# A change to a kernel

A Trainium2 kernel in raw Bass. Each change is traced through the code before it is run; then its result is given, and at the end why.

## The inputs

From the reference program:

~~~python
D_MODEL = 1024
BATCH = 1
SEQ = 512
DEPTH = 1
DEC_BATCH = 1
DEC_SEQ = 512
PAST_LEN = 128
D_POOL = 512
POOL_WINDOWS = (2, 4, 8, 16)
N_POOL_GROUPS = len(POOL_WINDOWS)
POOL_GROUP = D_POOL // N_POOL_GROUPS
D_HYENA = 512
HYENA_ORDER = 2
SHORT_CONV = 3
FILTER_EMB = 33
FILTER_HIDDEN = 64
DECAY_TARGET = 1e-2
FAST_DECAY_PCT = 0.3
SLOW_DECAY_PCT = 1.5
N_BRANCH = 2
D_IN = D_POOL + (HYENA_ORDER + 1) * D_HYENA + N_BRANCH * D_MODEL
PEER_HEADS = 8
PEER_NKEYS = 128
PEER_EXPERTS = PEER_NKEYS * PEER_NKEYS
PEER_DQ = 256
PEER_DHALF = PEER_DQ // 2
PEER_TOPK = 16
TOKEN_BLOCK = 128
EPS = 1e-6
kernel_name = "pool_hyena_peer_gated_encoder"
_drawn_inputs = setup_inputs
def setup_inputs(seed: int = 0) -> dict:
    key = jax.random.key(seed)
    ks = jax.random.split(key, 26)
    f32 = jnp.float32
    nrm = lambda k, shape, scale: jax.random.normal(k, shape, f32) * scale
    L_ = DEPTH
    return {
        "x_prompt": nrm(ks[0], (BATCH, SEQ, D_MODEL), 1.0),
        "x_sample": nrm(ks[1], (DEC_BATCH, DEC_SEQ, D_MODEL), 1.0),
        "norm1_g": 1.0 + nrm(ks[2], (L_, D_MODEL), 0.05),
        "w_in": nrm(ks[3], (L_, D_MODEL, D_IN), D_MODEL ** -0.5),
        "pool_w": nrm(ks[4], (L_, N_POOL_GROUPS, POOL_GROUP, POOL_GROUP), POOL_GROUP ** -0.5),
        "pool_scale": 1.0 + nrm(ks[5], (L_, D_POOL), 0.1),
        "conv_w": nrm(ks[6], (L_, SHORT_CONV, (HYENA_ORDER + 1) * D_HYENA), SHORT_CONV ** -0.5),
        "conv_b": nrm(ks[7], (L_, (HYENA_ORDER + 1) * D_HYENA), 0.01),
        "filt_w1": nrm(ks[8], (L_, FILTER_EMB, FILTER_HIDDEN), FILTER_EMB ** -0.5),
        "filt_b1": nrm(ks[9], (L_, FILTER_HIDDEN), 0.1),
        "filt_f1": 1.0 + nrm(ks[10], (L_, FILTER_HIDDEN), 0.1),
        "filt_w2": nrm(ks[11], (L_, FILTER_HIDDEN, FILTER_HIDDEN), FILTER_HIDDEN ** -0.5),
        "filt_b2": nrm(ks[12], (L_, FILTER_HIDDEN), 0.1),
        "filt_f2": 1.0 + nrm(ks[13], (L_, FILTER_HIDDEN), 0.1),
        "filt_w3": nrm(ks[14], (L_, FILTER_HIDDEN, 2 * D_HYENA), 0.04 * FILTER_HIDDEN ** -0.5),
        "hyena_bias": nrm(ks[15], (L_, D_HYENA), 1.0),
        "w_pool_out": nrm(ks[16], (L_, D_POOL, D_MODEL), D_POOL ** -0.5),
        "w_hyena_out": nrm(ks[17], (L_, D_HYENA, D_MODEL), D_HYENA ** -0.5),
        "w_o": nrm(ks[18], (L_, D_MODEL, D_MODEL), D_MODEL ** -0.5),
        "norm2_g": 1.0 + nrm(ks[19], (L_, D_MODEL), 0.05),
        "peer_wq": nrm(ks[20], (L_, D_MODEL, PEER_HEADS * PEER_DQ), D_MODEL ** -0.5),
        "peer_keys": nrm(ks[21], (L_, PEER_HEADS, 2, PEER_NKEYS, PEER_DHALF), PEER_DHALF ** -0.5),
        "peer_u": nrm(ks[22], (L_, PEER_EXPERTS, D_MODEL), D_MODEL ** -0.5),
        "peer_v": nrm(ks[23], (L_, PEER_EXPERTS, D_MODEL), PEER_TOPK ** -0.5),
        "normf_g": 1.0 + nrm(ks[24], (D_MODEL,), 0.05),
    }
def setup_inputs(seed=0):
    import zlib
    import numpy as np
    out = dict(_drawn_inputs(seed))
    spreads = {}
    factors = {'conv_b': 4.427, 'filt_b1': 3.514, 'filt_f1': 5.539, 'filt_b2': 3.551, 'filt_f2': 6.09}
    for name, (base, spread) in spreads.items():
        noise = np.random.default_rng([zlib.crc32(name.encode()), seed]).standard_normal(out[name].shape)
        drawn = base * np.exp(spread * noise) if base else spread * noise
        out[name] = __import__('jax').numpy.asarray(drawn.astype(out[name].dtype))
    for name, factor in factors.items():
        out[name] = (out[name] * factor).astype(out[name].dtype)
    return out
~~~

## The kernel

This version passes the check below. Parts that the changes do not touch are left out, as marked.

~~~python
from contextlib import ExitStack
import concourse.bass as bass
import numpy as np
from concourse import mybir
F32 = mybir.dt.float32
F32R = mybir.dt.float32r
U32 = mybir.dt.uint32
ALU = mybir.AluOpType
ACT = mybir.ActivationFunctionType
X = mybir.AxisListType.X
P = 128
D = 1024
# ... lines 13 to 44 left out
class Mem:
# ... lines 46 to 55 left out
    def release(self):
# ... lines 57 to 61 left out
        while self.held:
# ... lines 63 to 69 left out
NG, ND = len(GATHERED), len(DENSE)
# ... lines 71 to 161 left out
def in_turn(*parts):
    parts = list(parts)
    while parts:
# ... lines 165 to 182 left out
class Walk:
# ... lines 184 to 187 left out
    def upto(self, now):
        while self.at is not None and self.at <= now:
# ... lines 190 to 207 left out
class Pre:
# ... lines 209 to 211 left out
    def __init__(self, m, dram, tag, seq, split, units, banks, ring, small, given=None):
        self.dram, self.tag, self.seq, self.split, self.units = dram, tag, seq, split, units
# ... lines 214 to 265 left out
        self.at_w = {u: i for i, u in enumerate(self.weights)}
        self.lows_of = [i for i, (kind, _) in enumerate(self.weights) if kind in split]
    def share(self, order):
        self.bank_of, self.before, self.guest, taken = [], [], {}, []
        last = [(-1, None, None)] * len(self.banks)
        for at, (reader, guest, held) in enumerate(order):
# ... lines 272 to 318 left out
        before = self.before[self.job[kind, n] + u]
        if before is not None:
            pe.wait_ge(*before)
    def sync(self, sp):
# ... lines 323 to 330 left out
        for kind, n in self.units:
# ... lines 332 to 346 left out
            if (kind, n) == ("z", 2 * CT - 1) or kind in ("f", "i"):
                while ci < {"z": 4, "f": n + 5, "i": len(self.consts)}[kind]:
# ... lines 349 to 402 left out
    def first_loads(self, sp):
# ... lines 404 to 407 left out
        for r, tile in enumerate((X1_T, V_T, X1_T + 1)):
# ... lines 409 to 430 left out
    def tensor(self, pe):
        S = self.small
        pe.wait_ge(S.here, S.ALL)
        for kind, n in self.units:
# ... lines 435 to 470 left out
            elif kind == "i":
                for u in range(CT):
                    self.free(pe, kind, n, u)
                for e, k in enumerate(DFT_ORDER):
# ... lines 475 to 530 left out
        S = self.small
# ... lines 532 to 637 left out
        S = self.small
# ... lines 639 to 749 left out
    def pool(self, dve, s, j):
# ... lines 751 to 753 left out
        while width < w:
# ... lines 755 to 764 left out
    def lows(self, pool):
        for i, wi in enumerate(self.lows_of):
# ... lines 767 to 773 left out
        self.dram, self.cols, self.banks = dram, cols, banks
# ... lines 775 to 896 left out
        arena, exact = m.sb("arena0", [P, 90 * KB]), m.sb("exact0", [P, 64 * KB], F32R)
# ... lines 898 to 973 left out
            for unit in units:
                next(pre, None)
                if unit == ("t1", 2 * LT - 1):
                    flt.sin(act, 1)
        @block.vector
        def _(dve):
            s = Steps(dve, steps)
            r = [Steps(dve, sem) for sem in steps_r]
            def route(i):
                dve.wait_ge(p.s_read, 2 * i + 2)
                for _ in in_turn(*(route_head(rooms[n], R.ranked[n], dve, r[n], p.sc[i % 2][:, GATHERED[n]], i) for n in range(2))):
                    pass
                dve.sem_inc(p.routed_here, 1)
            flt.argument(dve, s, 0)
            pre = p.vector(dve)
            next(pre)
            next(pre)
            for unit in units:
                if unit == ("o", 0):
                    dve.wait_ge(flt.kf_out, 16)
                next(pre, None)
                kind, n = unit
                if unit == ("t1", 2 * LT - 1):
                    flt.argument(dve, s, 1)
                for t in TAPS.get(unit, ()):
                    flt.decayed(dve, t)
                if unit == ("z", 5):
                    flt.even_odd(dve)
                for t in SPEC.get(unit, ()):
                    flt.keep_spec(dve, s, t)
                if kind == "s" and n % 2:
                    route(n // 2)
def beat_of(tick, lag, rows):
    if tick < lag:
        return int(tick)
    if tick < lag + 2 * (rows - lag):
        return int(lag + (tick - lag) / 2)
    return int(rows + tick - lag - 2 * (rows - lag))
def tick_of(n, lag, rows):
    return min(n, lag) + 2 * max(0, min(n, rows) - lag) + max(0, n - rows)
def second_and_experts(nc, dram, R, small, handed, out):
    NU, NV, NSC, NW, NO = 6, 7, 4, 3, 6
    Q, GJ = 4, 4
    ROWS = NG * P
    LAG = P + 6
    BEATS = ROWS + LAG
    TICKS = 2 * ROWS
    CHUNKS = TD // 8
    BLOCKS = TD // 32
    GROUPS = P // GJ
    JOBS = 2 * ND
    SOFT = tuple(range(TT))
    HERE = (4, 5)
    US = 1.5
    units = units_of(True)
    probe = Pre.span(units, ())
    LAST = beat_of(probe / US, LAG, ROWS)
    TURNED = beat_of(sum(Pre.span([u], ()) for u in units if u[0] not in ("q", "s")) / US, LAG, ROWS)
    EARLY = CHUNKS // ND * 2
    ROUTED = ((2, 112, 2), (3, 150, 2), (6, LAST + 50, 1), (7, 420, 1))
    CHOSEN = {1: (40, 1), 4: (LAST + 1, 4), 5: (LAST + 8, 2)}
    RANKED_AT = (2, 51, 149, 187, LAST + 4, LAST + 13, LAST + 124, 494)
    GATED_AT = (8, 58, 152, 191, LAST + 6, LAST + 20, LAST + 130, 502)
    GAP = 14
    DOT_AT = [n if n < 2 * P else max(n, 2 * P + GAP + 3 * (n - 2 * P) // 4) for n in range(ROWS)]
    assert 191 < LAST and LAST + 13 < 2 * P + GAP and LAST + 12 < P * 2 + 7 and LAST + 128 < 3 * P
    CHUNK_AT = [GATED_AT[2] + 3 + 3 * c for c in range(EARLY // 2)]
    CHUNK_AT += [CHUNK_AT[-1] + 3 + 3 * c for c in range(EARLY // 2)]
    CHUNK_AT += [max(CHUNK_AT[-1] + 3, GATED_AT[4]) + 3 + c + c // 2 for c in range(EARLY // 2)]
    BY_ACT = [c for c in range(CHUNKS) if c < EARLY or c % 2 == 0]
    BY_DVE = [c for c in range(CHUNKS) if c not in BY_ACT]
    ON_STAGE = [0 if k < 8 else k % 2 for k in range(BLOCKS)]
    FIRST = LAG + 2 * (CHUNK_AT[-1] + 6 - LAG)
    PACE = (TICKS - 16 - FIRST) / (P + 4.0)
    at_step = lambda k: beat_of(FIRST + PACE * k, LAG, ROWS)
    PRODUCT_AT = [at_step(j) for j in range(P)]
    JOB_AT = [at_step(GJ * (q // JOBS + 1) + (0.4, 0.8, 1.4, 1.8, 2.4, 2.8)[q % JOBS]) for q in range(GROUPS * JOBS)]
    WEIGHT_AT = [at_step(j + 0.6) for j in range(P)]
    GELU_AT = [at_step(j + 0.4) for j in range(P)]
    SUM_AT = [at_step(GJ * (q // JOBS + 1) + (0.9, 1.3, 1.9, 2.3, 2.9, 3.3)[q % JOBS]) for q in range(GROUPS * JOBS)]
# ... lines 1054 to 1061 stand in the diff
        u_row = [m.sb(f"u_row{b}", [P, D]) for b in range(NU)]
        v_all = m.sb("v_rows", [P, NV, D])
        v_row = [v_all[:, b] for b in range(NV)]
        xb = [m.sb(f"x_tile{b}", [P, D]) for b in range(2)]
        prod = [m.sb(f"prod{b}", [P, D]) for b in range(2)]
        rooms = [Room(prod[n]) for n in range(2)]
        ident = small.ident
        sc = [m.sb(f"sc{b}", [P, 2, NK]) for b in range(NSC)]
        key = m.sb("key", [P, 2, P])
        row_f, row_u = m.sb("row_f", [P, P]), [m.sb(f"row_u{b}", [P, P], U32) for b in range(2)]
        row_t = [m.sb(f"row_t{b}", [P, P], U32) for b in range(3)]
        lead = m.sb("lead", [P, H, TOPK])
        gate = [m.sb(f"gate{b}", [P, H, TOPK]) for b in range(2)]
        gate_d = m.sb("gate_d", [P, H, TOPK])
        gate_sum = m.sb("gate_sum", [P, H])
        dots = [m.sb(f"dots{b}", [P, P]) for b in range(2)]
        act_e = m.sb("act_e", [P, P])
        diag = m.sb("diag", [P, Q, 32 * 32])
        ss = m.sb("e_ss", [P, TT])
        sel_t = [m.sb(f"sel_t{b}", [P, 2, P]) for b in range(2)]
        gate_t, gate_n = [m.sb(f"gate_t{b}", [P, P]) for b in range(2)], [m.sb(f"gate_n{b}", [P, P]) for b in range(2)]
        tail = m.sb("arena", [P, 68 * KB])
        place = lambda kb, *shape: cut(handed.hand, int(kb * KB), *shape) if kb < 28 else cut(tail, int((kb - 28) * KB), *shape)
        uw = [place(28 + 4 * b, D) for b in range(NW)]
        vw = [place(kb, D) for kb in (40, 44, 48, 52, 88, 92)]
        x_t = place(16, KD, TD)
        gt = [place(6 * b, BLOCKS, GJ * 32) for b in range(2)]
        actd = [place(76 + 6 * b, GJ, TD) for b in range(2)]
        h, gain_f = place(56, D), place(60, D)
        acc = place(64, ND, D)
        gel = [cut(handed.hand, 12 * KB + b * TD, TD) for b in range(2)]
        stage = [place(kb, P, 32) for kb in (64, 0)]
        hot_a = [place(80 + 4 * b, 8, P) for b in range(2)]
        hot_b = [place(88 + 4 * b, 8, P) for b in range(2)]
        v_ps = [m.ps(f"v_ps{n}", [P, 512]) for n in range(2)]
        wide = [m.ps(f"wide_ps{n}", [P, 512]) for n in range(2)]
        job_ps = [m.ps(f"job_ps{n}", [P, 512]) for n in range(2)]
        turn_ps, gate_ps = m.ps("turn_ps", [P, 512]), m.ps("gate_ps", [P, 512])
        row_ps, tr_ps, act_ps = turn_ps[:, 0:P], turn_ps[:, P:512], turn_ps[:, P:2 * P]
        p = Pre(m, dram, "p1", 1, (), units, [wide[0], wide[1], job_ps[0], job_ps[1], gate_ps], 3, small, handed)
        at = place
        p.ss, p.rstd = at(60, 3 * LT), at(60.5, 3 * LT)
        p.gain = at(44, D)
        p.xn_hi, p.xn_lo = handed.xn, None
        p.w_raw = handed.w_raw
        p.normed = [at(48 + 4 * b, D) for b in range(2)]
        p.z, p.uc, p.uc0 = at(28, CT, L), [at(36 + 2 * b, L) for b in range(2)], [at(48 + 2 * b, L) for b in range(2)]
        p.sig = [[at(36 + 2 * b, L) for b in range(2)]]
        p.brp = at(40, CT, L)
        p.sq, p.pooled, p.inv_cnt = at(56, D), at(36, L), at(38, L)
        p.a_pad, p.sums = at(52, L + 2 * PAD), [at(54.0625 + 2.0625 * b, L + 2 * PAD) for b in range(2)]
        p.c_ring = [at(56 + 2 * b, L) for b in range(4)]
        p.mix = at(48, KD, L)
        p.h = at(28, LT, D)
        p.keys, p.q, p.sc = at(56, 2 * H, NK), [at(44 + 2 * b, L) for b in range(2)], [at(28 + 4 * b, LT, 2, NK) for b in range(2)]
        p.y = v_all[:, 0:4].rearrange("p a (b c) -> p (a b) c", b=2)
        p.zt = v_all[:, 4:6].rearrange("p a (b c) -> p (a b) c", b=2)
        p.kf0 = v_all[:, 6, 0:C]
        spare = diag[:].rearrange("p q c -> p (q c)")
        p.prods = [spare[:, b * L:(b + 1) * L] for b in range(4)]
        p.kf = [spare[:, (2 + b) * D:(3 + b) * D].rearrange("p (a c) -> p a c", a=2) for b in range(2)]
        u_in = [m.sem(f"e_u_in{b}") for b in range(NU)]
        v_in = [m.sem(f"e_v_in{b}") for b in range(NV)]
        sc_in = [m.sem(f"e_sc_in{b}") for b in range(NSC)]
        x_in = [m.sem(f"e_x_in{b}") for b in range(2)]
        uw_in = [m.sem(f"e_uw_in{b}") for b in range(NW)]
        vw_in = [m.sem(f"e_vw_in{b}") for b in range(NO)]
        gt_in = [m.sem(f"e_gt_in{b}") for b in range(2)]
        stage_out = [m.sem(f"e_stage_out{b}") for b in range(2)]
        const_in, xt_in, acc_in, h_in, scored, rows_done, rows_turned, rows_t_done, steps, steps_r0, steps_r1, dot_done = (m.sem(f"e_{n}") for n in (
            "const_in", "xt_in", "acc_in", "h_in", "scored", "rows_done", "rows_turned", "rows_t_done", "steps", "steps_r0", "steps_r1", "dot_done"))
        exp_done, gel_done, act_done, act_turned, diag_done, v_used, lead_done, gate_done = (m.sem(f"e_{n}") for n in (
            "exp_done", "gel_done", "act_done", "act_turned", "diag_done", "v_used", "lead_done", "gate_done"))
        sel_turned, sel_copied, a_done, sq_done, b_done, d_done, hot_used, evicted = (m.sem(f"e_{n}") for n in (
            "sel_turned", "sel_copied", "a_done", "sq_done", "b_done", "d_done", "hot_used", "evicted"))
        u_used, gel_read, weighted, job_done, summed = (m.sem(f"e_{n}") for n in (
            "u_used", "gel_read", "weighted", "job_done", "summed"))
        added, ms, root, inv, normed, stored, cleared, pre_gone = (m.sem(f"e_{n}") for n in (
            "added", "ms", "root", "inv", "normed", "stored", "cleared", "pre_gone"))
        order, unit, held = [], 0, ()
        for n in range(CHUNK_AT[EARLY]):
            while unit < len(units) and p.begin[units[unit]] <= tick_of(n, LAG, ROWS) * US:
                kind, i = units[unit]
                jobs = [job for job, owner in enumerate(p.owner) if owner[:2] == (kind, i)]
                order += [(p.read_by(job), None, ()) for job in jobs]
                if kind == "r" and i % KD in (0, KD - 1):
                    held = () if i % KD else tuple(jobs)
                unit += 1
            for c in range(EARLY):
                if n == CHUNK_AT[c] + 2:
                    order += [((evicted, 2 * c + u + 1), (c, u), held) for u in range(2)]
        assert unit == len(units)
        p.share(order)
        def gate_bank(c, u):
            return p.banks[p.guest[c, u][0]] if c < EARLY else (gate_ps, wide[0])[u]
        block = ctx.enter_context(nc.Block())
        END = BEATS + 24
        ADD_AT = [P * (g + 2) + 7 for g in range(NG)]
        assert ADD_AT[-1] < END
        @block.sync
        def _(sp):
            def load_x(g):
                tt = GATHERED[g]
                if g >= 2:
                    sp.wait_ge(dot_done, (g - 1) * P)
                sp.dma_start(xb[g % 2][:], dram["xn2"][:, tt * D:(tt + 1) * D]).then_inc(x_in[g % 2], 16)
            def load_scores(r, hd):
                k = r * H + hd
                if k >= NSC:
                    sp.wait_ge(scored, k - NSC + 1)
                sp.dma_start(sc[k % NSC][:].rearrange("p a k -> p (a k)"),
                             dram["scores"][ROUTED[r][0], hd]).then_inc(sc_in[k % NSC], 16)
            def load_h(g):
                tt = GATHERED[g]
                if g:
                    sp.wait_ge(stored, 16 * g)
                sp.dma_start(h, dram["h"][:, tt * D:(tt + 1) * D]).then_inc(h_in, 16)
            def load_dense(kind, j):
                if kind == 0:
                    if j >= NW:
                        sp.wait_ge(u_used, j - NW + 1)
                    sp.dma_start(uw[j % NW], dram["peer_ut"][j]).then_inc(uw_in[j % NW], 16)
                elif kind == 1:
                    if j >= 2:
                        sp.wait_ge(weighted, GJ * (j - 1))
# ... lines 1187 to 1194 stand in the diff
                sp.dma_start(out[tt // LT][tt % LT * P:(tt % LT + 1) * P, :], src).then_inc(stored, 16)
            pre = Walk(p.sync(sp))
            load_x(0)
            for hd in range(NSC):
                load_scores(0, hd)
            load_x(1)
            done = 0
            for n in range(END):
                pre.upto(tick_of(n, LAG, ROWS) * US)
                if n == TURNED + 4:
                    for b in range(2):
                        sp.wait_ge(p.n_out[b], 16 * sum(t % 2 == b for t in p.stored))
                    load_x(2)
                if n == LAST + 3:
                    assert pre.at is None
                    p.drain(sp)
                    sp.sem_inc(pre_gone, 1)
                    sp.wait_ge(p.scored, 2 * H)
                    load_h(0)
                    sp.dma_start(gain_f, dram["normf_g"].broadcast_to([P, D])).then_inc(const_in, 16)
                    for k in range(2 * H, 2 * H + NSC):
                        load_scores(2, k - 2 * H)
                for r in range(len(ROUTED)):
                    for hd in range(H):
                        k = r * H + hd
                        past = ROUTED[(k - NSC) // H]
                        if k >= NSC and not 2 * H <= k < 2 * H + NSC and n == past[1] + 8 // past[2] * ((k - NSC) % H + 1):
                            load_scores(r, hd)
                if n == LAST + 12:
                    sp.wait_ge(p.routed_here, H)
                    for d in range(ND):
                        sp.dma_start(x_t[:, :, d * P:(d + 1) * P], dram["xt"][:, d].rearrange("p (k q) -> p k q", k=KD)
# ... lines 1227 to 1233 stand in the diff
                        sp.wait_ge(stage_out[b], 16 * ON_STAGE.count(b))
                    sp.dma_start(acc, dram["h"][:, DENSE[0] * D:(DENSE[-1] + 1) * D].rearrange("p (n d) -> p n d", n=ND)
                                 ).then_inc(acc_in, 16)
                if n >= CHUNK_AT[-1] + 5:
                    while done < len(LOADS) and LOADS[done][0] <= n:
                        load_dense(*LOADS[done][1:])
                        done += 1
                for g in range(NG):
                    if g >= 3 and n == P * (g - 1) + 40:
                        load_x(g)
                    if n == ADD_AT[g] + 6 and g + 1 < NG:
                        put(GATHERED[g], h, g + 1)
                    if n == ADD_AT[g] + 30 and g + 1 < NG:
                        load_h(g + 1)
            put(GATHERED[NG - 1], h, NG)
            for d in range(ND):
                put(DENSE[d], acc[:, d], NG + d + 1)
            sp.wait_ge(stored, 16 * TT)
        @block.gpsimd
        def _(pool):
            def fetch_u(n):
                g, e = n // P, n % P
                if e == 0:
                    pool.wait_ge(rows_done, g + 1)
                if n >= NU:
                    pool.wait_ge(dot_done, n - NU + 1)
                pool.indirect_dma_start(u_row[n % NU][:], None, dram["peer_u"],
                                        bass.IndirectOffsetOnAxis(row_u[g % 2][:, e:e + 1], 0)).then_inc(u_in[n % NU], 16)
            def fetch_v(n):
                g, i = n // P, n % P
                t = i % Q * 32 + i // Q
                if i == 0:
                    pool.wait_ge(rows_t_done, g + 1)
                if n >= NV:
                    pool.wait_ge(v_used, n - NV + 1)
                pool.indirect_dma_start(v_row[n % NV], None, dram["peer_v"],
                                        bass.IndirectOffsetOnAxis(row_t[g % 3][:, t:t + 1], 0)).then_inc(v_in[n % NV], 16)
            pool.memset(p.a_pad, 0.0).then_inc(p.zeroed, 1)
            for n in range(BEATS):
                if n == LAG - 4:
                    pool.wait_ge(p.y_added, CT)
                    pool.memset(diag[:], 0.0).then_inc(cleared, 1)
                for r in range(ROWS):
                    if DOT_AT[r] == n:
                        fetch_u(r)
                if n >= LAG:
                    fetch_v(n - LAG)
        @block.tensor
        def _(pe):
            tr_reader = []
            def turn_free():
                if tr_reader:
                    pe.wait_ge(*tr_reader)
            def turn_rows(g):
                pe.wait_ge(rows_done, g + 1)
                if g:
                    pe.wait_ge(rows_t_done, g)
                turn_free()
                pe.transpose(row_ps, row_f[:], ident[:]).then_inc(rows_turned, 1)
            def turn_selection(d, e):
                pe.wait_ge(gate_done, e + 1)
                turn_free()
                tr_reader[:] = [sel_copied, d + 1]
                pe.wait_ge(rows_t_done, sum(t in GATHERED for t in SOFT[:e]))
                for a in range(2):
                    pe.transpose(tr_ps[:, a * P:(a + 1) * P], key[:, a], ident[:])
                pe.transpose(tr_ps[:, 2 * P:3 * P], gate_d[:].rearrange("p h r -> p (h r)"), ident[:]).then_inc(sel_turned, 1)
            def gates(c, u):
                pe.wait_ge(a_done, c + 1)
                if c in BY_ACT:
                    pe.wait_ge(b_done, BY_ACT.index(c) + 1)
                else:
                    pe.wait_ge(d_done, BY_DVE.index(c) + 1)
                if c < EARLY:
                    pe.wait_ge(*p.guest[c, u][1])
                elif c == EARLY:
                    pe.wait_ge(evicted, 2 * c)
                    pe.wait_ge(p.s_read, 2 * H)
                else:
                    pe.wait_ge(evicted, 2 * c + u - 1)
                for v in range(4):
                    last = pe.matmul(gate_bank(c, u)[:].rearrange("p (a t) -> p t a", t=4)[:, v], hot_b[c % 2][:, 4 * u + v],
                                     hot_a[c % 2][:, 4 * u + v], start=True, stop=True)
                last.then_inc(hot_used, 1)
            def product(j):
                pe.wait_ge(uw_in[j % NW], 16 * (j // NW + 1))
# ... lines 1320 to 1324 left out
                for k in range(KD):
                    last = pe.matmul(wide[j % 2][:, 0:TD], uw[j % NW][:, k * P:(k + 1) * P], x_t[:, k],
                                     start=k == 0, stop=k == KD - 1)
                last.then_inc(u_used, 1)
            def job(q):
                g, d, half = q // JOBS, q % JOBS // 2, q % 2
                if q % JOBS == 0:
                    pe.wait_ge(weighted, GJ * (g + 1))
# ... lines 1333 to 1336 left out
                for jj in range(GJ):
                    j = g * GJ + jj
                    if q % JOBS == 0:
                        pe.wait_ge(vw_in[j % NO], 16 * (j // NO + 1))
                    last = pe.matmul(job_ps[q % 2][:], actd[g % 2][:, jj, d * P:(d + 1) * P],
                                     vw[j % NO][:, half * 512:(half + 1) * 512], start=jj == 0, stop=jj == GJ - 1)
                last.then_inc(job_done, 1)
# ... lines 1344 to 1364 left out
            jd, jq = 0, 0
            for n in range(END):
                pre.upto(tick_of(n, LAG, ROWS) * US)
                for e, tile in enumerate(SOFT):
                    if tile in GATHERED and n == RANKED_AT[e] + 2:
                        turn_rows(GATHERED.index(tile))
                    if tile in DENSE and n == GATED_AT[e] + 1:
                        turn_selection(DENSE.index(tile), e)
                for c in range(CHUNKS):
                    for u in range(2):
                        if n == CHUNK_AT[c] + 2:
                            gates(c, u)
                if n % P == 4 and P < n < ROWS + P:
                    turn_act(n // P - 1)
                if n >= LAG + 3 and n < BEATS and (n - LAG) % Q == 3:
                    quad((n - LAG) // Q)
                while jd < P and PRODUCT_AT[jd] <= n:
                    product(jd)
                    jd += 1
                    while jq < GROUPS * JOBS and JOB_AT[jq] <= n and (jd >= P or JOB_AT[jq] < PRODUCT_AT[jd]):
                        job(jq)
                        jq += 1
                while jq < GROUPS * JOBS and JOB_AT[jq] <= n:
                    job(jq)
                    jq += 1
            while jq < GROUPS * JOBS:
                job(jq)
                jq += 1
        @block.scalar
        def _(act):
            def exp(e):
                act.wait_ge(lead_done, e + 1)
                tile = SOFT[e]
                if tile in DENSE:
                    if DENSE.index(tile):
                        act.wait_ge(sel_turned, DENSE.index(tile))
                    act.activation(gate_d[:], lead[:], ACT.Exp).then_inc(exp_done, 1)
                else:
                    g = GATHERED.index(tile)
                    if g >= 2:
                        act.wait_ge(act_done, g - 1)
                    act.activation(gate[g % 2][:], lead[:], ACT.Exp).then_inc(exp_done, 1)
            def copy_selection(d):
                act.wait_ge(sel_turned, d + 1)
                if d >= 2:
                    act.wait_ge(a_done, 16 * (d - 1))
                    act.wait_ge(b_done, 16 * (d - 1))
                act.activation(sel_t[d % 2][:].rearrange("p a t -> p (a t)"), tr_ps[:, 0:2 * P], ACT.Copy)
                act.activation(gate_t[d % 2][:], tr_ps[:, 2 * P:3 * P], ACT.Copy)
                act.activation(gate_n[d % 2][:], tr_ps[:, 2 * P:3 * P], ACT.Copy, scale=-1.0).then_inc(sel_copied, 1)
            def hot_square(c):
                d, t0 = c // 16, c % 16 * 8
                act.wait_ge(sel_copied, d + 1)
                if c >= 2:
                    act.wait_ge(hot_used, 2 * (c - 1))
                for v in range(8):
                    last = act.activation(hot_b[c % 2][:, v], R.iota[:], ACT.Square,
                                          bias=sel_t[d % 2][:, 1, t0 + v:t0 + v + 1], scale=-1.0)
                last.then_inc(sq_done, 1)
            def hot_relu(c):
                d, t0 = c // 16, c % 16 * 8
                act.wait_ge(sq_done, BY_ACT.index(c) + 1)
                for v in range(8):
                    last = act.activation(hot_b[c % 2][:, v], hot_b[c % 2][:, v], ACT.Relu,
                                          bias=gate_t[d % 2][:, t0 + v:t0 + v + 1], scale=gate_n[d % 2][:, t0 + v:t0 + v + 1])
                last.then_inc(b_done, 1)
            def evict(c, u):
                k = c // 4
                act.wait_ge(hot_used, 2 * c + u + 1)
                if c % 4 == 0 and u == 0:
                    before = ON_STAGE[:k].count(ON_STAGE[k])
                    if before:
                        act.wait_ge(stage_out[ON_STAGE[k]], 16 * before)
                    elif ON_STAGE[k]:
                        act.wait_ge(pre_gone, 1)
                        act.wait_ge(p.routed_here, H)
                t0 = c % 4 * 8 + 4 * u
                act.activation(stage[ON_STAGE[k]][:, :, t0:t0 + 4], gate_bank(c, u)[:].rearrange("p (a t) -> p a t", t=4),
                               ACT.Copy).then_inc(evicted, 1)
                if c % 4 == 3 and u == 1:
# ... lines 1445 to 1450 stand in the diff
                    act.wait_ge(weighted, j - 1)
                else:
                    act.wait_ge(stage_out[1], 16 * ON_STAGE.count(1))
                act.activation(gel[j % 2], wide[j % 2][:, 0:TD], ACT.Gelu_apprx_tanh).then_inc(gel_read, 1)
            def gelu(g):
                act.wait_ge(dot_done, (g + 1) * P)
                if g:
                    act.wait_ge(act_turned, g)
                act.activation(act_e[:], dots[g % 2][:], ACT.Gelu_apprx_tanh).then_inc(gel_done, 1)
            def rms_root(n):
# ... lines 1461 to 1467 stand in the diff
                        for u in range(2):
                            evict(c, u)
                pre.upto(tick_of(n, LAG, ROWS) * US)
                for e, tile in enumerate(SOFT):
                    if n == RANKED_AT[e] + 1:
                        exp(e)
                    if tile in DENSE and n == GATED_AT[e] + 1:
                        copy_selection(DENSE.index(tile))
                for c in range(CHUNKS):
                    if n == CHUNK_AT[c] + 3 and c >= EARLY:
                        for u in range(2):
                            evict(c, u)
                    if n == CHUNK_AT[c] and c in BY_ACT:
                        hot_square(c)
                        if c >= EARLY:
                            hot_relu(c)
                    if n == CHUNK_AT[c] + 1 and c < EARLY:
                        hot_relu(c)
                if n % P == 0 and P <= n <= ROWS:
                    gelu(n // P - 1)
                for g in range(NG - 1):
                    if n == ADD_AT[g] + 2:
                        rms_root(g)
# ... lines 1491 to 1496 stand in the diff
        def _(dve):
            s = Steps(dve, steps)
            r = [Steps(dve, sem) for sem in (steps_r0, steps_r1)]
            def chosen(e):
                tile = SOFT[e]
                if e:
                    dve.wait_ge(exp_done, e)
                ready = (sel_turned, DENSE.index(SOFT[e - 1]) + 1) if e and SOFT[e - 1] in DENSE else None
                yield from ranks(R, R.ranked[e % 2], dve, r[0], lead)
                yield from chosen_keys(R, dve, r[0], prod, key, ready)
                if tile in GATHERED:
                    g = GATHERED.index(tile)
                    if g:
                        dve.wait_ge(rows_turned, g)
                    if g >= 2:
                        dve.wait_ge(dot_done, (g - 1) * P)
                    r[0].did(dve.scalar_tensor_tensor(out=row_f[:], in0=key[:, 0], scalar=float(NK), in1=key[:, 1],
                                                      op0=ALU.mult, op1=ALU.add))
                    r[0].settle()
                    r[0].did(dve.tensor_copy(row_u[g % 2][:], row_f[:]))
                    r[0].settle()
                    dve.sem_inc(rows_done, 1)
                dve.sem_inc(lead_done, 1)
            def turned_rows(g):
                dve.wait_ge(rows_turned, g + 1)
                if g >= 3:
                    dve.wait_ge(v_used, (g - 2) * P)
                dve.tensor_copy(row_t[g % 3][:], row_ps).then_inc(rows_t_done, 1)
            def gates(e):
                tile = SOFT[e]
                g = gate_d if tile in DENSE else gate[GATHERED.index(tile) % 2]
                dve.wait_ge(exp_done, e + 1)
                s.did(dve.tensor_reduce(gate_sum[:], g[:], X, ALU.add))
                s.settle()
                s.did(dve.reciprocal(gate_sum[:], gate_sum[:]))
                s.settle()
                dve.tensor_tensor(g[:], g[:], gate_sum[:].unsqueeze(2).broadcast_to([P, H, TOPK]),
                                  ALU.mult).then_inc(gate_done, 1)
            def hot(c):
                d, t0 = c // 16, c % 16 * 8
                dve.wait_ge(sel_copied, d + 1)
                if c >= 2:
                    dve.wait_ge(hot_used, 2 * (c - 1))
                dve.tensor_tensor(hot_a[c % 2], sel_t[d % 2][:, 0, t0:t0 + 8].unsqueeze(2).broadcast_to([P, 8, P]),
                                  R.iota[:].unsqueeze(1).broadcast_to([P, 8, P]), ALU.is_equal).then_inc(a_done, 1)
                if c in BY_DVE:
                    for v in range(8):
                        last = dve.tensor_scalar(hot_b[c % 2][:, v], R.iota[:], sel_t[d % 2][:, 1, t0 + v:t0 + v + 1],
                                                 gate_t[d % 2][:, t0 + v:t0 + v + 1], ALU.is_equal, ALU.mult)
                    last.then_inc(d_done, 1)
            def dot(n):
                g, e = n // P, n % P
                if e == 0:
                    dve.wait_ge(x_in[g % 2], 16 * (g // 2 + 1))
                dve.wait_ge(u_in[n % NU], 16 * (n // NU + 1))
                dve.tensor_tensor_reduce(out=u_row[n % NU][:], in0=u_row[n % NU][:], in1=xb[g % 2][:], scale=1.0, scalar=0.0,
                                         op0=ALU.mult, op1=ALU.add, accum_out=dots[g % 2][:, e:e + 1]).then_inc(dot_done, 1)
            def weigh(g):
                dve.wait_ge(gel_done, g + 1)
                dve.wait_ge(gate_done, SOFT.index(GATHERED[g]) + 1)
                dve.tensor_tensor(act_e[:], act_e[:], gate[g % 2][:].rearrange("p h r -> p (h r)"),
                                  ALU.mult).then_inc(act_done, 1)
            def set_diag(g):
                dve.wait_ge(act_turned, g + 1)
                if g:
                    dve.wait_ge(v_used, g * P)
                else:
                    dve.wait_ge(cleared, 1)
                dve.tensor_copy(diag[:, :, ::33], act_ps.rearrange("p (q c) -> p q c", q=Q)).then_inc(diag_done, 1)
            def weight_dense(j):
                g = j // GJ
                dve.wait_ge(gel_read, j + 1)
                if j == 0:
                    dve.wait_ge(hot_used, 2 * CHUNKS)
                if j % GJ == 0:
                    dve.wait_ge(gt_in[g % 2], 16 * (g // 2 + 1))
                    if g >= 2:
                        dve.wait_ge(job_done, JOBS * (g - 1))
                dve.tensor_tensor(actd[g % 2][:, j % GJ].rearrange("p (k t) -> p k t", k=BLOCKS),
                                  gel[j % 2].rearrange("p (k t) -> p k t", k=BLOCKS),
                                  gt[g % 2][:, :, j % GJ * 32:j % GJ * 32 + 32], ALU.mult).then_inc(weighted, 1)
            def sum_dense(q):
                d, half = q % JOBS // 2, q % 2
                dve.wait_ge(job_done, q + 1)
                if q >= JOBS:
                    dve.wait_ge(summed, q - JOBS + 1)
# ... lines 1583 to 1605 left out
            def route_here(i):
                dve.wait_ge(p.s_read, 2 * i + 2)
                yield from in_turn(*(route_head(rooms[b], R.ranked[SOFT.index(tile) % 2], dve, r[b],
                                                p.sc[i % 2][:, tile - LT], i) for b, tile in enumerate(HERE)))
# ... lines 1610 to 1622 left out
            routes = [(first, pace, route_tile(q)) for q, (tile, first, pace) in enumerate(ROUTED)]
            routes += [(first, pace, chosen(e)) for e, (first, pace) in CHOSEN.items()]
            here = []
            def route_on(n, half):
# ... lines 1627 to 1630 left out
                for _ in range(2):
                    while here and next(here[0], "end") == "end":
# ... lines 1633 to 1635 left out
            for n in range(END):
                while pre.at is not None and pre.at <= tick_of(n, LAG, ROWS) * US:
# ... lines 1638 to 1647 left out
                for e, tile in enumerate(SOFT):
# ... lines 1649 to 1664 left out
                while jw < P and WEIGHT_AT[jw] <= n:
                    weight_dense(jw)
                    jw += 1
                while js < GROUPS * JOBS and SUM_AT[js] <= n:
# ... lines 1669 to 1676 left out
            while js < GROUPS * JOBS:
                sum_dense(js)
                js += 1
            dve.wait_ge(summed, GROUPS * JOBS)
# ... lines 1681 to 1715 left out
def layouts(a):
# ... lines 1717 to 1722 left out
    out = {
# ... lines 1724 to 1733 left out
        "peer_u": a["peer_u"][0], "peer_v": a["peer_v"][0],
# ... lines 1735 to 1740 left out
    dram = {n: nc.dram_tensor(f"in_{n}", v.shape, F32, kind="ExternalInput").ap() for n, v in arrays.items()}
    dram["x"] = (dram["x0"], dram["x1"])
    for n, shape in SCRATCH.items():
        dram[n] = nc.dram_tensor(f"tmp_{n}", shape, F32, kind="Internal").ap()
# ... lines 1745 to 1755 left out
~~~

## The check

Each version is built for the chip and then run in the instruction-level simulator with its race detector on. The run must end, and the outputs must be finite and agree with the reference within bounds. A version can fail by a data race, a semaphore race, a deadlock, NaN or inf, wrong values, a read of memory that it has not written, or a refusal by the build. The simulator fills memory that was never written with NaN and refuses most reads of bytes that still belong to an earlier tile. The race detector takes semaphore waits and drains, with what follows from them, as order. Queue order serves between TensorE's matmuls and transposes, except in the row-tile case below; on another engine it does not order a compute instruction's write after an earlier compute instruction's read, whatever the distance. It also counts as data races, when nothing orders them, two engines on one PSUM bank and 32-partition quadrant, reads included; two matmuls from different row tiles of one tiling mode into one bank and quadrant; and two Pool instructions in which different Q7 cores both read or both write the same 16 partitions, the cores being counted from each operand's start partition. A wait on an engine's compute instruction covers its earlier compute instructions. Most reads of SBUF or PSUM bytes last written under another tensor's name are refused, padding included.

## Change 1, to the kernel above

~~~diff
--- before.py
+++ after.py
@@ -1054,8 +1054,7 @@
     LOAD_U_AT = [at_step(j - 1.9) for j in range(P)]
     LOAD_V_AT = [at_step(j // 4 * 4 + (1.0, 2.0, 2.9, 2.95)[j % 4]) if j >= NO else 0 for j in range(P)]
     LOAD_G_AT = [at_step(4 * g - 3.2) if g >= 2 else 0 for g in range(GROUPS)]
-    LOADS = sorted([(b, 0, j) for j, b in enumerate(LOAD_U_AT) if j >= NW] + [(b, 2, j) for j, b in enumerate(LOAD_V_AT) if j >= GJ]
-                   + [(b, 1, g) for g, b in enumerate(LOAD_G_AT)])
+    LOADS = sorted([(b, 0, j) for j, b in enumerate(LOAD_U_AT) if j >= NW] + [(b, 1, g) for g, b in enumerate(LOAD_G_AT)])
     with ExitStack() as ctx:
         m = Mem(nc, ctx)
         ctx.callback(m.release)
@@ -1187,8 +1186,6 @@
                     sp.dma_start(gt[j % 2], dram["gates"][:, :, GJ * 32 * j:GJ * 32 * (j + 1)].rearrange("k p a -> p k a")
                                  ).then_inc(gt_in[j % 2], 16)
                 else:
-                    if j >= NO:
-                        sp.wait_ge(job_done, JOBS * ((j - NO) // GJ + 1))
                     sp.dma_start(vw[j % NO], dram["peer_v"][j * P:(j + 1) * P, :]).then_inc(vw_in[j % NO], 16)
             def put(tt, src, n):
                 sp.wait_ge(normed, n)
@@ -1227,7 +1224,7 @@
                                      ).then_inc(xt_in, 16)
                     for j in range(NW):
                         load_dense(0, j)
-                    for j in range(GJ):
+                    for j in range(NO):
                         load_dense(2, j)
                 if n == CHUNK_AT[-1] + 5:
                     for b in range(2):
@@ -1445,6 +1442,9 @@
                     act.wait_ge(evicted, 8 * (k + 1))
                     act.dma_start(dram["gates"][k], stage[ON_STAGE[k]].rearrange("p a t -> p (a t)")
                                   ).then_inc(stage_out[ON_STAGE[k]], 16)
+            def load_v(j):
+                act.wait_ge(job_done, JOBS * ((j - NO) // GJ + 1))
+                act.dma_start(vw[j % NO], dram["peer_v"][j * P:(j + 1) * P, :]).then_inc(vw_in[j % NO], 16)
             def gelu_dense(j):
                 act.wait_ge(u_used, j + 1)
                 if j >= 2:
@@ -1461,7 +1461,7 @@
                 act.wait_ge(ms, n + 1)
                 act.activation(ss[:, n:n + 1], ss[:, n:n + 1], ACT.Sqrt).then_inc(root, 1)
             pre = Walk(p.scalar(act))
-            jg = 0
+            jg, jl = 0, NO
             for n in range(END):
                 for c in range(EARLY):
                     if n == CHUNK_AT[c] + 3:
@@ -1491,6 +1491,9 @@
                 while jg < P and GELU_AT[jg] <= n:
                     gelu_dense(jg)
                     jg += 1
+                while jl < P and LOAD_V_AT[jl] <= n:
+                    load_v(jl)
+                    jl += 1
             for n in range(NG - 1, TT):
                 rms_root(n)
         @block.vector
~~~

### Trace

1. Hunks in order.
 - LOADS loses its kind-2 entries, so SP's late list carries only `uw` and `gt` loads.
 - `load_dense` kind 2 loses `sp.wait_ge(job_done, ...)`; it touches `vw`, `vw_in`, `job_done`.
 - The early SP burst at `n == LAST + 12` now loads kind 2 for j in `range(NO)` instead of `range(GJ)`: `vw[4]` and `vw[5]` move there.
 - ACT gains `load_v(j)`, with a wait on `job_done` and a DMA into `vw[j % NO]` that increments `vw_in[j % NO]`.
 - ACT gains counter `jl = NO`.
 - ACT's beat loop gains a while loop over LOAD_V_AT, after `gelu_dense`.

2. Sizes. JOB_AT indexes a tuple of six by `q % JOBS` and `JOBS = 2 * ND`, which fits ND = 3; HERE and SOFT with TT = 8 then fit NG = 5. TD = 384, CHUNKS = TD // 8 = 48, EARLY = 48 // 3 * 2 = 32. GROUPS = 32, JOBS = 6, NO = 6. The defining line of DENSE, whose length is ND, is left out; the argument below needs only that a last third of chunks exists.

3. The ACT queue: can `load_v` block ACT so that the jobs it waits for never come? First trip: j = 6 waits `job_done >= 6 * (0 // 4 + 1) = 6`, that is jobs 0 to 5, group 0. Those need `weighted >= 4`, thus `gel_read` for j 0 to 3. LOAD_V_AT[6] is step 4 + 2.9 = 6.9, while GELU_AT[3] is step 3.4, so those gelus stand earlier on ACT. Job 5 is at step 4 + 2.8 = 6.8. If it needs sums, DVE's earlier work at that point includes `weight_dense` up to about j = 6 (step 6.6), needing gelu 6 at step 6.4, again ahead on ACT. Even when beats round to the same n, the gelu loop precedes the load loop.

4. Middle trips: j = 8 (step 9.0) and 9 (step 10.0) wait 6; j = 10 (step 10.9) waits 6 * (4 // 4 + 1) = 12, job 11 being at step 8 + 2.8 = 10.8. Job 12 (step 12.4) reads j = 8 to 11, whose last load is at step 10.95. Last trip: j = 127 waits 6 * (121 // 4 + 1) = 186, the jobs of groups 0 to 30; it stands at step 126.95, within the schedule, and feeds group 31 from step 128.4. LOAD_V_AT rises with j, so `jl` skips nothing. No cycle appears in printed lines; some waits in `job` are left out.

5. The `vw_in` semaphore: SP increments it for j < 6, ACT for later ones. Can load j + 6 count towards j's wait? `load_v(j + 6)` waits for `job_done` of the group holding j, and the first job of that group has waited `vw_in[j % NO] >= 16 * (j // NO + 1)`. So only one load per slot is in flight. The refills also cannot overwrite a block still read by PE, since the wait covers the whole group. The DMA is a plain copy from ACT, which the Trainium skill allows as HWDGE.

6. The removed SP wait applied only to `j >= NO`; SP now issues only j = 0 to 5 there. That hunk loses nothing.

7. The moved load of j = 4 and 5. Where do these buffers lie? `vw = [place(kb, D) for kb in (40, 44, 48, 52, 88, 92)]`, with D floats = 4 KiB: `vw[4]` takes 88 to 92 and `vw[5]` takes 92 to 96 of the arena. `hot_b = [place(88 + 4 * b, 8, P) for b in range(2)]`: 8 * 128 * 4 bytes = 4 KiB, at 88 to 92 and 92 to 96. These are exactly the same bytes, cut from the same `tail` tensor. Blocks 0 to 3 at 40 to 56 do not touch `hot_b`.

8. When is `hot_b` in use? ACT writes it in `hot_square(c)` and `hot_relu(c)`, DVE in `hot(c)` for BY_DVE, and PE reads it in `gates(c, u)`, for all 48 chunks. CHUNK_AT for the last third starts at `max(CHUNK_AT[-1] + 3, GATED_AT[4]) + 3`, and GATED_AT[4] = LAST + 6, so the first such chunk is no sooner than beat LAST + 9, and c = 47 adds 15 + 7 = 22, beat LAST + 31 or later. The burst is at LAST + 12, in the midst of these.

9. Beats are only places in program order, so does a semaphore hold the early DMA back? SP before it: `sp.wait_ge(p.routed_here, H)`, earlier `p.scored >= 2 * H`, `p.n_out`, the drain of `pre`, `x_in` and score waits. `load_dense(0, j)` for j < NW has no wait, and kind 2 has none now. `routed_here` counts DVE's routing of tiles 4 and 5. That routing writes `R.ranked`, and `chosen(4)`, placed by CHOSEN at LAST + 1, reads `R.ranked[4 % 2]`; selection of tile 4, its gate, `sel_turned`, `sel_copied` and then its chunks come behind that. So reaching H does not show that the last chunks are done; for a dense tile 4 they start after it. No wait on `hot_used`, `a_done`, `b_done` or `evicted` stands ahead of this DMA.

10. Is the other direction closed: does `hot_square` or `gates` wait for `vw_in[4]`? `hot_square` waits `sel_copied` and `hot_used >= 2 * (c - 1)`; `gates` waits `a_done`, `b_done` or `d_done`, and from `c == EARLY` on `evicted` and `s_read`. None follows from the DMA. Thus ACT's write of `hot_b[0]` for c = 46 and the DMA write of `vw[4]` are unordered, as are PE's reads and DVE's writes of `hot_b[1]` for c = 47 against `vw[5]`.

11. How was it held before? Loads 4 and 5 had LOAD_V_AT = 0 and came from LOADS only at `n >= CHUNK_AT[-1] + 5`, after SP waited `stage_out[b]` for every block. The store of each block waits `evicted >= 8 * (k + 1)`, and `evict` waits `hot_used`. That chain ordered every `hot_b` access before the load; the new place stands ahead of it in SP's program.

12. Consequence beyond the race: either the one-hot operand gets `peer_v` rows, spoiling gates, or `vw[4]` keeps one-hots and jobs of group 1 go wrong. Both are wrong values, but seen at the end. The bytes belong to one arena tensor, so a stale-name refusal does not precede.

13. Forecast: the ACT refills look sound. The unordered SP DMA into 88 to 96 KiB, against ACT, DVE and PE use of `hot_b` for the last chunks, holds on every schedule, since no semaphore links them. The race detector should report it first; a deadlock through left-out waits is a distant second.

Verdict before the run: it fails with a data race (chance of passing: 3 in 100).

### Result

The version failed with a data race.

~~~text
RaceCondition: Single-core race (core 0)
WRITE(arena) without proper synchronization with prior op READ(arena) which is PE instruction #2752, but this WRITE is only synchronized with PE instructions through #2743. The current op is SDMA packets on HWDGE queue of SP (qSPDynamicHW) engines 0,1,2,3,4,5,6,7,8,9,10,11,12,13,14,15 (#303 on engine 0).
Prior Instruction I-11530 :  PE Matmult wait:S[p1_q_done]>=16 out=[dt.float32@job_ps1_set:[[512, 128], [4, 128]]] in=[dt.float32@arena_set+14336:[[17408, 128], [1, 128]], dt.float32@arena_set+16384:[[17408, 128], [1, 128]]] start_tensor_calc=True stop_tensor_calc=True tile_size=(128, 128) tile_position=(0, 0) 
Current Instruction I-4100 :  SP DMACopy out=[dt.float32@arena_set+16384:[[17408, 128], [1, 1024]]] in=[dt.float32@in_peer_v_set+655360:[[1024, 128], [1, 1024]]] queue=qSPDynamicHW mode=Copy oob_is_err=True cce_op=AluOpType.bypass single_packet=False ant_dge_precooked=True  update:S[e_vw_in5]+=16
~~~

## Trying a fix

Steps 7 to 11 found this fault. `e_vw_in5` and source offset 655360 = 5 * 128 * 1024 name SP's load of `vw[5]`; arena offset 16384 floats is `hot_b[1]`, read by PE for an early, odd chunk in `job_ps1`. Loads 4 and 5 must follow the `stage_out` waits.

~~~diff
--- before.py
+++ after.py
@@ -1225,5 +1225,5 @@
                     for j in range(NW):
                         load_dense(0, j)
-                    for j in range(NO):
+                    for j in range(GJ):
                         load_dense(2, j)
                 if n == CHUNK_AT[-1] + 5:
@@ -1232,4 +1232,6 @@
                     sp.dma_start(acc, dram["h"][:, DENSE[0] * D:(DENSE[-1] + 1) * D].rearrange("p (n d) -> p n d", n=ND)
                                  ).then_inc(acc_in, 16)
+                    for j in range(GJ, NO):
+                        load_dense(2, j)
                 if n >= CHUNK_AT[-1] + 5:
                     while done < len(LOADS) and LOADS[done][0] <= n:
~~~

Both loads now follow SP's waits on every block's store, hence on the last use of `hot_b`. Each slot still gets one SP load before ACT's refills, so the `vw_in` counts stay right. `load_v(10)` waits for 12 jobs, which wait for load 4. What remains is a deadlock of ACT's new waits through left-out lines of `job` or `sum_dense`; the printed steps place each awaited job before its load, so this is unlikely. Chance of passing: 90 in 100.

The patched version passed the check.

The run confirms that the patch cures the fault: loads 4 and 5 again follow the last use of `hot_b`, and ACT keeps its refills; the patched version was not run on a chip. It gives up the early start of those two loads. "Loads 4 and 5 must follow the `stage_out` waits" is too strict: a wait `hot_used >= 2 * CHUNKS` ahead of them would also order them. No run tested either hunk alone.

## Why change 1 failed

The deciding rule is in the check: only semaphore waits and drains, with what follows from them, count as order here. Before the change, LOADS brought these two loads behind the `stage_out` waits, which follow from `evicted` and so from `hot_used`.

A chip would be exposed too (not run): the Trainium skill's architecture overview calls unsynced concurrent access to the same memory a real hazard, and the operand could become `peer_v` rows.

The trace in hindsight. The forecast was right. Steps 7 to 11 decided it: the shared bytes at 88 to 96 KiB, the missing wait and the earlier `stage_out` chain.

Step 9 is false in "`x_in` and score waits": SP never waits on `x_in` in the printed lines; `load_x` waits `dot_done`, with 128 for g = 2. The conclusion stands. Step 7 is false in "of the arena" for 88 to 96: these are KiB offsets of `place`, which takes 28 off for `tail`, and the tensor `arena` has only 68 KiB per partition. There `hot_b[1]` begins at 92 - 28 = 64 KiB, which is the message's 16384 floats; the overlap with `vw[5]` stands.

Steps 9, 10 and 13 speak of the last chunks, while the named read belongs to an early one: `gate_bank` returns a guest bank such as job_ps1 only for `c < EARLY`. The last-chunk pairs were unordered by the printed lines too, though the message does not name them.

Step 9 also rested on the left-out `p.sync` and `p.drain`; the message settles that they gave no cover for the named read. The patched version settles step 3's doubt: the ACT refills run without a deadlock.

To carry over. When a load is moved earlier into a buffer that shares arena bytes with another, list every user of those bytes by offset and find the wait that then stands ahead of the load; check whether the old place stood behind a wait that the new place precedes.
